# Transformer layer with sparse attention, retention and a routed expert feed-forward

A Trainium2 kernel in raw Bass, and a series of changes to it. Each change is traced through the code, then its result is given.

The kernel projects a normalised input in blocks of up to 512 columns, runs attention and retention, projects back, and sends tokens to 32 experts in teams of four. The sync engine streams expert weights as 24 chunks per team into `ring`, eight slots of 4096 floats whose bytes first serve as `flat`, `idx_buf` and other early buffers; chunks 8 to 10 of the first team go to `extra`. Each slot has a `landed` semaphore that the tensor engine awaits, and `ring_used` tells the sync engine how many chunks have been multiplied. Matmuls complete in program order (the Trainium skill, "TensorE: Matmul & The Clock Gate"), so an increment on the last matmul of a group covers the group. The scalar and vector engines split fp32 operands into high and low parts, apply activations and add the scattered results into `xs`.

## The inputs

The reference program's inputs, by name, type and shape:

~~~text
x: float32 [1, 256, 2048]
norm1_g: float32 [1, 2048]
w_in: float32 [1, 2048, 6736]
q_norm_g: float32 [1, 128]
k_norm_g: float32 [1, 128]
idx_k_ln_w: float32 [1, 64]
idx_k_ln_b: float32 [1, 64]
ret_norm_g: float32 [1, 1024]
w_out: float32 [1, 2048, 2048]
norm2_g: float32 [1, 2048]
w_group: float32 [1, 2048, 4]
w_router: float32 [1, 4, 2048, 8]
w1: float32 [1, 32, 2048, 512]
w3: float32 [1, 32, 2048, 512]
w2: float32 [1, 32, 512, 2048]
~~~

## The kernel

This version passes the check below. Parts that the changes do not touch are left out, as marked.

~~~python
import math
from contextlib import ExitStack
import numpy as np
import concourse.bass as bass
from concourse import mybir
F32 = mybir.dt.float32
F32R = mybir.dt.float32r
I32 = mybir.dt.int32
U32 = mybir.dt.uint32
ALU = mybir.AluOpType
ACT = mybir.ActivationFunctionType
AX = mybir.AxisListType.X
P = 128
SEQ, D = 256, 2048
TH = SEQ // P
C = D // P
CHUNK = 64
HEADS, HD, KV = 8, 128, 2
IH, ID = 16, 64
TOPK = min(256, SEQ // 4)
GROUPS, PER_GROUP = 4, 8
EXPERTS, FF = 32, 512
J = FF // P
EPS = 1e-6
IN_WIDTH = 1024 + 256 + 256 + 1024 + 64 + 16 + 4 * 1024
AQ, AK, AV, IQ, IK, IW, RQ, RK, RV, RG = 0, 1024, 1280, 1536, 2560, 2624, 2640, 3664, 4688, 5712
NB = 512
IN_BLOCKS = ([(IQ, NB), (IQ + NB, 304), (IQ + NB + 304, 288)] + [(AQ, NB), (AQ + NB, NB), (AK, NB)]
             + [(RQ + i * NB, NB) for i in range(8)])
BLOCKS = len(IN_BLOCKS)
SLOTS = 32
TEAM = P // SLOTS
PAIRS = TEAM // 2
WIDE = FF // 2
TEAMS = EXPERTS // TEAM
PASSES = SEQ // SLOTS
SENT, HIDDEN, OFF = -3.0e38, -1.0e38, -1.0e30
BLOCK_UNITS = 8
UNITS_IN = BLOCK_UNITS * BLOCKS
OUT_BLOCKS = D // NB
OUT_ORDER = ([(nb, e) for half in range(2) for nb in range(2) for e in range(4 * half, 4 * half + 4)]
             + [(nb, e) for nb in range(2, OUT_BLOCKS) for e in range(BLOCK_UNITS)])
UNITS = UNITS_IN + len(OUT_ORDER)
FLAT_FREE = 65
OUT_DONE = [UNITS_IN + OUT_ORDER.index((nb, BLOCK_UNITS - 1)) + 1 for nb in range(OUT_BLOCKS)]
RAW = 4
SPLIT = 4
X_PARTS = 4
X_COLS = D // X_PARTS
RING, EXTRA = 8, 3
UP_CHUNKS, DOWN_CHUNKS = 4 * TEAM, 2 * TEAM
TEAM_CHUNKS = UP_CHUNKS + DOWN_CHUNKS
LAST_GROUP = TEAM_CHUNKS - TEAM
LAST_PIECES = [(0, 0, 4), (1, 0, 2), (1, 2, 2)]
STORES = [(0, 2), (2, 1), (3, 1)]
IDENT, BEFORE, ONES, COS, SIN, REL, IOTA = 0, 128, 256, 384, 512, 640, 896
GID = IOTA + SEQ + 8
CONSTS = GID + EXPERTS
SSQ, RSTD, QKS, QKR, MU, VAR, M8, NEG, SUM, RCP, RETS, RETR, EPS_AT, SSQ2, RSTD2, SLOT_RSTD = (
    0, 2, 4, 24, 44, 48, 52, 68, 84, 100, 116, 132, 148, 150, 158, 160)
LOG_GAMMA = [math.log1p(-2.0 ** (-5 - h)) for h in range(HEADS)]
def first_slot(k):
    return (k + EXTRA) % RING
def chunk_slot(k):
    return k % RING
def first_landed(k):
    return 16 * ((k - EXTRA) // RING + 1)
FIRST_FILLS = [1 + sum(k % RING == slot for k in range(RING + EXTRA, TEAM_CHUNKS)) for slot in range(RING)]
def fills(slot):
    return 3 if slot % 2 == 0 else 1
def chunk_landed(k):
    slot = chunk_slot(k)
    before = k // RING if slot % 2 == 0 else 0
    return 16 * (FIRST_FILLS[slot] - fills(slot) + before + 1)
def build(nc, x, norm1_g, w_in, q_norm_g, k_norm_g, idx_k_ln_w, idx_k_ln_b, ret_norm_g, w_out,
          norm2_g, w_group, w_router, w1, w3, w2, consts, out):
    ctx = ExitStack()
    with ctx:
        def sb(name, shape, dt=F32):
            return ctx.enter_context(nc.sbuf_tensor(name, shape, dt))
        def sem(name):
            return ctx.enter_context(nc.semaphore(name))
        base = (nc.sbuf_base + 31) // 32 * 32
        ring = sb("ring", [P, RING, 4096])
        def under_ring(name, at, n, dt=F32, parts=P):
            return nc.alloc_sbuf_tensor_at(name, [parts, n], dt, offset=base + 4 * at)
        FLAT = TH * IN_WIDTH
        flat = under_ring("flat", 0, FLAT)
        idx_buf = under_ring("idx_buf", FLAT, 2048)
# ... lines 90 to 114 left out
        ps = ctx.enter_context(nc.psum_tensor("ps", [P, 8, 512], F32))
# ... lines 116 to 146 left out
        def zhi(c, n=1):
            return zT_half[c // 8][:, c % 8 * SEQ:(c % 8 + n) * SEQ]
        def zlo(c, n=1):
            return zT_half[c // 8][:, 2048 + c % 8 * SEQ:2048 + (c % 8 + n) * SEQ]
        def x2_block(th, nb):
            return xs[:, th, nb * NB:(nb + 1) * NB].rearrange("p (i c) -> p c i", c=C)
        def z_block(th, nb):
            return z[:, th, :].rearrange("p (c i) -> p c i", c=C)[:, :, nb * 32:nb * 32 + 32]
        def mixedT(c, n=1):
            base = (IN_WIDTH if c >= 4 else 0) + (c % 4) * SEQ
            return flat[:, base:base + n * SEQ]
        stage_g = half_buf[:, 1024:1088]
        stage_r = half_buf[:, 1088:1600].rearrange("p (g n) -> p g n", g=GROUPS)
        GATES = EXPERTS + GROUPS
# ... lines 161 to 180 left out
        def hm_lhsT(m, j):
            at = SLOTS * (2 * (m % 2) + j // 2)
            return hm_T[:, 2 * (m // 2) + j % 2, at:at + SLOTS]
# ... lines 184 to 234 left out
        def s(*us):
            return [("s", u, "dve") for u in us]
        def a(kind, *what):
            return [(kind, w, "act") for w in what]
# ... lines 239 to 249 left out
        def freed(n):
            who = uses[n][2]
            signal = {"act": act_freed, "dve": dve_freed, "inner": inner_ready}[who]
            return signal, sum(1 for w in uses[:n + 1] if w[2] == who)
        def bank(kind, what):
            return ps[:, 4 + number[(kind, what)] % 4, :]
        def zT_part(nb, th):
            return zT[:, nb % 2, :, th * P:(th + 1) * P]
        def block_cols(pos):
            return IN_BLOCKS[pos]
        def unit(u):
            if u >= UNITS_IN:
                nb, e = OUT_ORDER[u - UNITS_IN]
                return BLOCKS + nb, (2 * e, 2 * e + 1), NB
            pos, e = u // BLOCK_UNITS, u % BLOCK_UNITS
            return pos, (2 * e, 2 * e + 1), block_cols(pos)[1]
        def split(buf, u):
            return buf[:, (u % SPLIT) * 1024:(u % SPLIT) * 1024 + 2 * unit(u)[2]]
        def raw(u):
            n = 2 * unit(u)[2]
            at = u // 2 % RAW * 2048 + u % 2 * n
            return raw_buf[:, at:at + n]
        def width(th):
            return (th + 1) * P
        block = ctx.enter_context(nc.Block())
        @block.sync
        def _(sp):
            def load_x(i):
                cols = slice(i * X_COLS, (i + 1) * X_COLS)
                sp.dma_start(xs[:, :, cols], x_t[:, :, cols]).then_inc(x_in[i], 16)
            load_x(0)
            sp.dma_start(ident, consts[:, IDENT:IDENT + P]).then_inc(ident_in, 16)
            sp.dma_start(g_rows[:, :], norm1_g.rearrange("l (c p) -> (l c) p", p=P)).then_inc(g1_in, 16)
            def load(k, number, dst=None, signal=None):
                if k < UP_CHUNKS:
                    pair, up, half, m = k // 8, k // 4 % 2, k // 2 % 2, k % 2
                    expert = bass.ds(number * TEAM + 2 * pair + m, 1)
                    src = (w3_v if up else w1_v)[expert, :, half * 4096:(half + 1) * 4096]
                else:
                    half, m = (k - UP_CHUNKS) // TEAM, k % TEAM
                    src = w2_v[bass.ds(number * TEAM + m, 1), half]
                if dst is None:
                    dst, signal = ring[:, chunk_slot(k), :], landed[chunk_slot(k)]
                sp.dma_start(dst, src.rearrange("o p n -> (o p) n")).then_inc(signal, 16)
            def load_matrix(k, number):
                pair, up, m = k // 8, k // 4 % 2, k // 2 % 2
                src = (w3_v if up else w1_v)[bass.ds(number * TEAM + 2 * pair + m, 1)]
                slot = chunk_slot(k)
                sp.dma_start(ring[:, slot:slot + 2, :].rearrange("p a n -> p (a n)"),
                             src.rearrange("o p n -> (o p) n")).then_inc(landed[slot], 16)
            def load_first(k):
                if k < RING:
                    load(k, 0, ring[:, first_slot(k), :], landed[first_slot(k)])
                else:
                    load(k, 0, extra[k - RING][:, 0:4096], extra_landed[k - RING])
            for q in range(UNITS // 2):
                if q == 1:
                    for i in range(1, X_PARTS):
                        load_x(i)
                if q >= RAW:
                    sp.wait_ge(lo_done, 2 * (q - RAW) + 2)
                at = raw_buf[:, q % RAW * 2048:(q % RAW + 1) * 2048]
                if 2 * q >= UNITS_IN:
                    nb, e = OUT_ORDER[2 * q - UNITS_IN]
                    src, c, col, n = w_out_v, 2 * e, nb * NB, NB
                else:
                    col, n = block_cols(q // 4)
                    src, c = w_in_v, q % 4 * 4
                sp.dma_start(at[:, 0:4 * n].rearrange("p (c n) -> p c n", c=4),
                             src[:, c:c + 4, col:col + n]).then_inc(raw_landed[q % RAW], 16)
                if q == FLAT_FREE:
                    sp.wait_ge(bank_full, rt_turned)
                if FLAT_FREE <= q < FLAT_FREE + 4:
                    load_first((q - FLAT_FREE - EXTRA) % RING)
            def matrices(it, number):
                for k in range(0, UP_CHUNKS, 2):
                    sp.wait_ge(ring_used, it * TEAM_CHUNKS + (k + 1 - RING + 1))
                    load_matrix(k, number)
            def team(it, number):
                matrices(it, number)
                for k in range(UP_CHUNKS, TEAM_CHUNKS):
                    sp.wait_ge(ring_used, it * TEAM_CHUNKS + (k - RING + 1))
                    load(k, number)
            def last_team(it):
                matrices(it, TEAMS - 1)
                for k in range(UP_CHUNKS, LAST_GROUP):
                    sp.wait_ge(ring_used, it * TEAM_CHUNKS + (k - RING + 1))
                    load(k, TEAMS - 1)
                for i, (j, n, count) in enumerate(LAST_PIECES):
                    at = j * D + n * NB
                    for m in range(TEAM):
                        k = LAST_GROUP + m
                        if i == 0:
                            sp.wait_ge(ring_used, it * TEAM_CHUNKS + (k - RING + 1))
                        src = w2_v[(TEAMS - 1) * TEAM + m, 1]
                        sp.dma_start(ring[:, chunk_slot(k), at:at + count * NB],
                                     src[:, at:at + count * NB]).then_inc(piece_in[i], 16)
                for n, count in STORES:
                    sp.wait_ge(added, it * 8 + (16 + TH * (n + count)))
                    cols = slice(n * NB, (n + count) * NB)
                    sp.dma_start(out_t[:, :, cols], xs[:, :, cols]).then_inc(stored, 16)
            sp.wait_ge(lo_done, UNITS - 4)
            load_first(1)
            sp.wait_ge(unit_used, UNITS - 4)
            load_first(3)
            sp.wait_ge(lo_done, UNITS)
            load_first(2)
            sp.wait_ge(unit_used, UNITS)
            load_first(4)
            load_first(9)
            sp.wait_ge(logits_done, TH)
            sp.wait_ge(ssq_done, TH + 2 * OUT_BLOCKS)
            load_first(10)
            sp.wait_ge(z_done, 2 * OUT_BLOCKS)
            load_first(8)
            for k in range(RING + EXTRA, TEAM_CHUNKS):
                sp.wait_ge(ring_used, k - RING + 1 if k >= 2 * RING + EXTRA else k - RING - EXTRA + 1)
                load(k, 0)
            with sp.Fori(1, TEAMS - 1) as it:
                team(it, it)
            sp.wait_ge(flag_ready, 1)
            over = sp.value_load(flag[0:1, 0:1], min_val=0, max_val=1)
            with sp.If(over > 0):
                team(TEAMS - 1, TEAMS - 1)
                with sp.Fori(1, PASSES - 1) as pass_:
                    with sp.Fori(0, TEAMS) as number:
                        team(pass_ * TEAMS + number, number)
                with sp.Fori(0, TEAMS - 1) as number:
                    team(number + (PASSES - 1) * TEAMS, number)
                last_team(PASSES * TEAMS - 1)
            with sp.Else():
                last_team(TEAMS - 1)
            sp.wait_ge(stored, 16 * len(STORES))
        @block.gpsimd
        def _(pool):
            pool.wait_ge(z_turned, 8)
            for dst, src in ((gain_q, q_norm_g), (gain_k, k_norm_g), (ln_w, idx_k_ln_w), (ln_b, idx_k_ln_b)):
                pool.dma_start(dst, src.partition_broadcast(P).rearrange("p l n -> p (l n)")).then_inc(gains_in, 16)
            pool.dma_start(gr_rows[:, :], ret_norm_g.rearrange("l (h d) -> (l h) d", d=HD)).then_inc(ret_gain_in, 16)
            pool.dma_start(const[:, P:CONSTS], consts[:, P:CONSTS]).then_inc(const_in, 16)
# ... lines 390 to 398 left out
            for part, blocks in ((RQ, 8), (RK, 10)):
                pool.wait_ge(evacuated, 2 * blocks)
                for th in range(TH):
# ... lines 402 to 410 left out
                    pool.tensor_tensor(v[:, :, 0, :], rot[:, 0], rot[:, 1], ALU.subtract)
                    pool.tensor_tensor(v[:, :, 1, :], rot[:, 2], rot[:, 3], ALU.add).then_inc(rotated, 1)
                    pool.wait_ge(rotated, n)
            pool.wait_ge(ret_ready, 2)
# ... lines 415 to 421 left out
            for nb in range(OUT_BLOCKS):
                for th in range(TH):
                    pool.wait_ge(x2_done, 2 * nb + th + 1)
                    pool.tensor_copy(z_block(th, nb), x2_block(th, nb)).then_inc(z_done, 1)
            pool.wait_ge(z_done, 2 * OUT_BLOCKS)
            pool.wait_ge(ring_used, 3 * TEAM)
            for nb in range(OUT_BLOCKS):
                for th in range(TH):
                    pool.tensor_copy(x2_block(th, nb), z_block(th, nb)).then_inc(acc_ready, 1)
        @block.scalar
        def _(act):
            def norm_root(dst, src, n, signal):
                nc.scalar.activation(dst, src, ACT.Sqrt, bias=st[:, EPS_AT:EPS_AT + 1], scale=1.0 / n).then_inc(signal, 1)
            act.wait_ge(eps_set, 1)
            nc.scalar.activation(st[:, RSTD:RSTD + 1], st[:, EPS_AT:EPS_AT + 1], ACT.Sqrt).then_inc(warmed, 1)
# ... lines 437 to 439 left out
            def round_z(k):
                act.wait_ge(z_turned, k + 1)
                for c in (2 * k, 2 * k + 1):
                    nc.scalar.activation(zhi(c), ps[:, k, c % 2 * 256:(c % 2 + 1) * 256],
                                         ACT.Copy, scale=g_col[:, c:c + 1]).then_inc(zT_hi_done, 1)
            def square_x(th):
                nc.scalar.activation((half_buf, idx_buf)[th][:, :], xs[:, th, :], ACT.Square,
                                     accum_out=st[:, SSQ + th:SSQ + th + 1]).then_inc(ssq_done, 1)
            def round_unit(u):
                act.wait_ge(raw_landed[u // 2 % RAW], 16 * (u // 2 // RAW + 1))
                if u >= SPLIT:
                    act.wait_ge(unit_used, u - SPLIT + 1)
                nc.scalar.copy(split(w_hi, u), raw(u)).then_inc(hi_done, 1)
# ... lines 453 to 459 left out
            def take(kind, what, dst, extra=None, func=None):
# ... lines 461 to 465 left out
                if func is None:
                    nc.scalar.copy(dst, src).then_inc(act_freed, 1)
                else:
                    nc.scalar.activation(dst, src, func).then_inc(act_freed, 1)
            def flat2(ap):
                return ap.rearrange("p c t -> p (c t)")
            dots = [(th, jj, par) for th, jn in ((0, 2), (1, 4)) for jj in range(jn) for par in range(2)]
            def relus(*ns):
                for n in ns:
                    take("dots", dots[n], relu[:, n % 4, :], (relu_read, n - 3) if n >= 4 else None, ACT.Relu)
# ... lines 476 to 484 left out
            def take_pt(*us):
                for u in us:
                    if u >= 2:
                        act.wait_ge(bank_full, number[("o", u - 2)] + 1)
                    take("pt", u, p_t[u % 2][:, 0:2 * width(units[u][0])])
# ... lines 490 to 501 left out
            def square_x2(nb):
                for th in range(TH):
# ... lines 504 to 506 left out
                    nc.scalar.activation(half_buf[:, at:at + NB], xs[:, th, nb * NB:(nb + 1) * NB], ACT.Square,
                                         accum_out=st[:, SSQ2 + i:SSQ2 + i + 1]).then_inc(ssq_done, 1)
                    act.wait_ge(ssq_done, TH + i + 1)
            def copy_zT(nb):
                for th in range(TH):
                    act.wait_ge(z_turned, 8 + 2 * nb + th + 1)
                    nc.scalar.copy(zT_part(nb, th), ps[:, 6 + th, :].rearrange("p (c t) -> p c t", c=4)).then_inc(zT_copied, 1)
            for u in range(UNITS):
# ... lines 515 to 521 left out
                if u == 7:
                    act.wait_ge(ssq_done, TH)
                    act.wait_ge(warmed, 1)
                    norm_root(st[:, RSTD:RSTD + TH], st[:, SSQ:SSQ + TH], D, root_done)
                if u == 11:
                    act.wait_ge(rstd_ready, 1)
                if u % BLOCK_UNITS == 3 and BLOCK_UNITS < u < UNITS_IN + BLOCK_UNITS:
                    evacuate(u // BLOCK_UNITS - 1)
# ... lines 530 to 618 left out
            nc.scalar.activation(st[:, RSTD:RSTD + 1], st[:, EPS_AT:EPS_AT + 1], ACT.Sqrt).then_inc(warmed, 1)
            act.wait_ge(rstd_ready, 2)
            norm_root(st[:, RSTD2:RSTD2 + TH], st[:, RSTD2:RSTD2 + TH], D, root_done)
            def gathered(g, js=range(4)):
# ... lines 623 to 635 left out
            for th in range(TH):
                nc.scalar.activation(small[:, th, 3:4], top8[:, th, 1, 1:2], ACT.Exp, bias=small[:, th, 2:3],
                                     scale=st[:, RSTD2 + th:RSTD2 + th + 1]).then_inc(e_expd, 1)
            gathered(0, (2, 3))
            def slot_rstd(it):
                act.wait_ge(gather_done, it * 4 + 4)
                nc.scalar.copy(st[:, SLOT_RSTD:SLOT_RSTD + PAIRS], ps[:, 7, 0:PAIRS]).then_inc(slot_rstd_ready, 1)
            slot_rstd(0)
            def activate(it):
                act.wait_ge(slot_rstd_ready, it + 1)
                act.wait_ge(ring_used, it * TEAM_CHUNKS + UP_CHUNKS)
                for a in range(PAIRS):
                    cols = slice(a * WIDE, (a + 1) * WIDE)
# ... lines 649 to 657 left out
            def team(it):
                activate(it)
                gathered(it + 1)
                turned(it)
                act.wait_ge(ring_used, it * TEAM_CHUNKS + TEAM_CHUNKS)
                for n in range(4):
                    nc.scalar.copy(y_sb[:, n * NB:(n + 1) * NB], ps[:, 4 + n, :]).then_inc(y_ready, 1)
            def last_team(it):
                activate(it)
                turned(it, more=False)
                for n in range(4):
                    act.wait_ge(y_whole, n + 1)
                    nc.scalar.copy(y_sb[:, n * NB:(n + 1) * NB], ps[:, 4 + n, :]).then_inc(y_ready, 1)
# ... lines 671 to 681 left out
        def _(v):
            order = [0]
            def ordered(ins):
                order[0] += 1
                ins.then_inc(dve_order, 1)
                v.wait_ge(dve_order, order[0])
            V = nc.vector
            V.memset(st[:, EPS_AT:EPS_AT + 1], EPS).then_inc(eps_set, 1)
            v.wait_ge(g_ready, 1)
            def rest_z(k):
                v.wait_ge(zT_hi_done, 2 * k + 2)
                for c in (2 * k, 2 * k + 1):
                    V.scalar_tensor_tensor(zlo(c), ps[:, k, c % 2 * 256:(c % 2 + 1) * 256],
                                           g_col[:, c:c + 1], zhi(c).bitcast(F32), ALU.mult, ALU.subtract).then_inc(zT_lo_done, 1)
            def rest_unit(u):
                v.wait_ge(hi_done, u + 1)
                V.tensor_tensor(split(w_lo, u), raw(u), split(w_hi, u).bitcast(F32), ALU.subtract).then_inc(lo_done, 1)
# ... lines 699 to 701 left out
            def centre_ik():
# ... lines 703 to 707 left out
                ordered(V.tensor_tensor(sq_i, ik, ik, ALU.mult))
                V.tensor_reduce(st[:, MU + 2:MU + 4], sq_i, AX, ALU.add).then_inc(ik_var, 1)
                v.wait_ge(ik_var, 1)
                ordered(V.tensor_scalar(iw, iw, IH ** -0.5 * ID ** -0.5, None, ALU.mult))
            def finish_ik():
# ... lines 713 to 715 left out
                for th in range(TH):
                    ordered(V.scalar_tensor_tensor(ik[:, th], ik[:, th], st[:, VAR + th:VAR + th + 1], ln_w,
                                                   ALU.mult, ALU.mult))
                    V.tensor_tensor(ik_dup[:, th, 0:ID], ik[:, th], ln_b, ALU.add)
                    V.tensor_tensor(ik_dup[:, th, ID:2 * ID], ik[:, th], ln_b, ALU.add).then_inc(index_ready, 1)
                ordered(V.memset(score, 0.0))
            def qk_squares(th):
                v.wait_ge(qk_squared, th + 1)
                V.tensor_reduce(st[:, QKS + heads * th:QKS + heads * (th + 1)],
                                sq[:, th, :].rearrange("p (h d) -> p h d", d=HD), AX, ALU.add).then_inc(qk_ssq, 1)
            def qk_scale(th):
                if th == 0:
# ... lines 728 to 747 left out
            def hide():
                for th in range(TH):
                    w = width(th)
                    last = V.memset(score[0:CHUNK, th, w - CHUNK:w], HIDDEN)
                ordered(last)
# ... lines 753 to 761 left out
            def mask():
                for th in range(TH):
                    w = width(th)
                    last = V.tensor_scalar(bias[:, th, 0:w], score[:, th, 0:w], SENT, OFF, ALU.is_gt, ALU.mult)
                ordered(last)
            def scores(*us):
                for u in us:
# ... lines 769 to 774 left out
                    V.scalar_tensor_tensor(p_u, bank("s", u).rearrange("p (h s) -> p h s", h=2)[:, :, 0:w], HD ** -0.5,
                                           bias[:, th, 0:w].unsqueeze(1).broadcast_to([P, 2, w]),
                                           ALU.mult, ALU.add).then_inc(dve_freed, 1)
                    v.wait_ge(dve_freed, freed(number[("s", u)])[1])
                    m = st[:, NEG + 2 * u:NEG + 2 * u + 2]
# ... lines 780 to 800 left out
            def ret_squares(th):
                v.wait_ge(ret_read, 4)
                V.tensor_reduce(st[:, RETS + 8 * th:RETS + 8 * th + 8], sq_r[:, th, :].rearrange("p (h d) -> p h d", d=HD),
                                AX, ALU.add).then_inc(ret_ssq, 1)
            def ret_scale(th):
                if th == 0:
# ... lines 807 to 812 left out
            def ret_gate(th):
                v.wait_ge(evacuated, TH * BLOCKS)
                V.tensor_tensor(ret[:, th], ret[:, th], rg[:, th], ALU.mult).then_inc(ret_ready, 1)
            def rest_mixed(i):
                v.wait_ge(mix_hi, i + 1)
                V.tensor_tensor(zlo(2 * i, 2), mixedT(2 * i, 2), zhi(2 * i, 2).bitcast(F32),
                                ALU.subtract).then_inc(mix_lo, 1)
# ... lines 820 to 826 left out
            def add_mixed(nb, th):
                xo = xs[:, th, nb * NB:(nb + 1) * NB]
                V.tensor_tensor(xo, xo, ps[:, 2 * (nb % 2) + th, :], ALU.add).then_inc(x2_done, 1)
            def router_weights():
                v.wait_ge(router_in, 80)
                v.wait_ge(g2_in, 32)
                for c0, part in gates_parts:
                    n = part.shape[1]
                    g2 = g2_gate[:, c0:c0 + n].unsqueeze(2)
                    for g in range(GROUPS):
                        V.tensor_tensor(part[:, :, g * 8:g * 8 + 8],
                                        stage_r[:, g].rearrange("p (c n) -> p c n", c=C)[:, c0:c0 + n],
                                        g2.broadcast_to([P, n, PER_GROUP]), ALU.mult)
                    V.tensor_tensor(part[:, :, EXPERTS:GATES], stage_g.rearrange("p (c n) -> p c n", c=C)[:, c0:c0 + n],
                                    g2.broadcast_to([P, n, GROUPS]), ALU.mult)
                v.wait_ge(*freed(number[("rt", 3)]))
                last = V.memset(ps[:, 4:6, GATES:GATES + 4], OFF)
                last.then_inc(router_laid, 1)
            for u in range(UNITS):
                if u < 8:
                    rest_z(u)
                rest_unit(u)
                if u == 8:
                    v.wait_ge(root_done, 1)
                    V.reciprocal(st[:, RSTD:RSTD + TH], st[:, RSTD:RSTD + TH]).then_inc(rstd_ready, 1)
                if u in (110, 111):
                    ret_squares(u - 110)
                if u == 111:
                    for i in range(4):
                        rest_mixed(i)
                if u in (114, 115):
                    ret_scale(u - 114)
                if u in (116, 117):
                    ret_gate(u - 116)
                if u == 120:
                    for k in range(4):
                        rest_rt(k)
                if u == 124:
                    router_weights()
                for nb in range(OUT_BLOCKS - 1):
                    if u == OUT_DONE[nb] + 3:
                        v.wait_ge(unit_used, OUT_DONE[nb])
# ... lines 869 to 916 left out
            def mark(ins):
                order[0] += 1
                ins.then_inc(dve_order, 1)
                return order[0]
            def top(th, a, src):
                n = mark(V.max(top8[:, th, a, :], src))
                v.wait_ge(dve_order, n)
                seen[th] = mark(V.max_index(idx8[:, th, a, :], top8[:, th, a, :], src))
            def top_index(th, a):
                v.wait_ge(dve_order, seen[th])
                seen[th] = mark(V.tensor_copy(idxf[:, th, a, 0:2], idx8[:, th, a, 0:2]))
            def mask_groups(th):
                v.wait_ge(dve_order, seen[th])
                seen[th] = mark(V.tensor_scalar(em[:, th, :], gid, idxf[:, th, 0, 0:1], OFF, ALU.not_equal, ALU.mult))
            def masked_logits(th):
                v.wait_ge(dve_order, seen[th])
                seen[th] = mark(V.tensor_tensor(em[:, th, :], em[:, th, :], ps[:, 4 + th, 0:EXPERTS], ALU.add))
            def group_logits(th):
                v.wait_ge(logits_done, th + 1)
                return ps[:, 4 + th, EXPERTS:EXPERTS + 8]
            def expert_logits(th):
                v.wait_ge(dve_order, seen[th])
                return em[:, th, :]
            top(0, 0, group_logits(0))
            top_index(0, 0)
            mask_groups(0)
            masked_logits(0)
            top(1, 0, group_logits(1))
            top(0, 1, expert_logits(0))
            top_index(1, 0)
            top_index(0, 1)
            mask_groups(1)
            masked_logits(1)
            v.wait_ge(ssq_done, TH + 2 * OUT_BLOCKS)
            V.tensor_reduce(st[:, RSTD2:RSTD2 + TH], st[:, SSQ2:SSQ2 + 2 * OUT_BLOCKS].rearrange("p (b t) -> p t b", t=TH), AX,
                            ALU.add).then_inc(rstd_ready, 1)
            top(1, 1, expert_logits(1))
            top_index(1, 1)
            v.wait_ge(dve_order, seen[1])
            ordered(V.tensor_tensor(oh, iota32.unsqueeze(1).unsqueeze(1).broadcast_to([P, TH, 2, EXPERTS]),
                                    idxf[:, :, 1, 0:2].unsqueeze(3).broadcast_to([P, TH, 2, EXPERTS]), ALU.is_equal))
            V.tensor_tensor(sel, oh[:, :, 0, :], oh[:, :, 1, :], ALU.add).then_inc(sel_ready, 1)
            v.wait_ge(sel_ready, 1)
            v.wait_ge(ranks_done, 1)
            ordered(V.scalar_tensor_tensor(posm, ps[:, 1, 0:2 * EXPERTS].rearrange("p (t e) -> p t e", t=TH), 1.0, sel,
                                           ALU.add, ALU.mult))
            def slots(src, g):
                pass_, number = (g >> 3) & (PASSES - 1), g & (TEAMS - 1)
                it = iota1[:, bass.ds(pass_ * SLOTS, SLOTS)].unsqueeze(1).unsqueeze(1).broadcast_to([P, TH, TEAM, SLOTS])
                col = src[:, :, bass.ds(number * TEAM, TEAM)].unsqueeze(3).broadcast_to([P, TH, TEAM, SLOTS])
                return it, col
            def pick_tokens(g):
                it, col = slots(posm, g)
                V.tensor_tensor(pick_p, col, it, ALU.is_equal).then_inc(pick_ready, 1)
            pick_tokens(0)
            v.wait_ge(root_done, 2)
            V.reciprocal(st[:, RSTD2:RSTD2 + TH], st[:, RSTD2:RSTD2 + TH]).then_inc(rstd_ready, 1)
            v.wait_ge(rstd_ready, 3)
            for th in range(TH):
                V.tensor_scalar(g_in[:, th, :], ps[:, 4 + th, EXPERTS:GATES], r2[th], None, ALU.mult)
                V.tensor_scalar(small[:, th, 0:1], top8[:, th, 0, 0:1], -1.0, r2[th], ALU.mult, ALU.mult)
                V.tensor_scalar(small[:, th, 2:3], top8[:, th, 1, 0:1], -1.0, r2[th], ALU.mult, ALU.mult).then_inc(bias_ready, 1)
            v.wait_ge(totals_done, 1)
            ordered(V.tensor_reduce(small[:, 0, 7:8], ps[:, 6, 0:EXPERTS], AX, ALU.max))
            V.tensor_scalar(flag[:, :], small[:, 0, 7:8], float(SLOTS), None, ALU.is_gt).then_inc(flag_ready, 1)
            v.wait_ge(g_expd, 2)
            v.wait_ge(e_expd, 2)
            ordered(V.tensor_scalar(small[:, :, 4:5], small[:, :, 3:4], 1.0, None, ALU.add))
            ordered(V.tensor_tensor(small[:, :, 4:5], small[:, :, 4:5], small[:, :, 1:2], ALU.mult))
            ordered(V.reciprocal(small[:, :, 5:6], small[:, :, 4:5]))
# ... lines 987 to 999 left out
            def team(it, more=True, scattering=True):
                v.wait_ge(gate_turned, it + 1)
                i, col = slots(posm, it)
                V.tensor_tensor(gate_p, col, i, ALU.is_equal).then_inc(pick_step, 1)
                v.wait_ge(pick_step, it + 1)
                V.tensor_tensor(gate_p, gate_p, slots(comb, it)[1], ALU.mult).then_inc(gate_ready, 1)
                v.wait_ge(gather_done, it * 4 + 4)
                if more:
                    pick_tokens(it + 1)
                if scattering:
                    add_scattered(it)
                for a in range(PAIRS):
                    cols = slice(a * WIDE, (a + 1) * WIDE)
                    v.wait_ge(silu_done, it * PAIRS + (a + 1))
                    last = V.scalar_tensor_tensor(hm[:, cols].rearrange("p (s q) -> p s q", s=2),
                                                  ps[:, 1, cols].rearrange("p (q s) -> p s q", s=2),
                                                  st[:, SLOT_RSTD + a:SLOT_RSTD + a + 1],
                                                  e_sb[:, cols].rearrange("p (q s) -> p s q", s=2), ALU.mult, ALU.mult)
                last.then_inc(hm_ready, 1)
            def add_scattered(it):
                for s in range(8):
                    v.wait_ge(scattered, it * 8 + (s + 1))
                    th, n = s // 4, s % 4
                    xo = xs[:, th, n * NB:(n + 1) * NB]
                    V.tensor_tensor(xo, xo, ps[:, 3 - s % 2, :], ALU.add).then_inc(added, 1)
            def last_team(it):
                team(it, more=False)
                for s in range(8):
                    v.wait_ge(scattered, it * 8 + (8 + s + 1))
                    n, th = s // TH, s % TH
                    xo = xs[:, th, n * NB:(n + 1) * NB]
                    V.tensor_tensor(xo, xo, ps[:, 3 - s % 2, :], ALU.add).then_inc(added, 1)
            team(0, scattering=False)
            v.wait_ge(acc_ready, 2 * OUT_BLOCKS)
            with v.Fori(1, TEAMS - 1) as it:
                team(it)
# ... lines 1036 to 1044 left out
        def _(pe):
# ... lines 1046 to 1091 left out
            def fill(kind, what):
                n = number[(kind, what)]
                if n >= 4:
                    pe.wait_ge(*freed(n - 4))
                return ps[:, 4 + n % 4, :]
# ... lines 1097 to 1102 left out
            def head_pair(part, k):
                return [proj[:, th, part + hh * HD:part + (hh + 1) * HD] for hh in (2 * k, 2 * k + 1) for th in range(TH)]
# ... lines 1105 to 1146 left out
            def ret_scores(*hs):
                for hh in hs:
                    b = fill("rs", hh)
                    mm(b[:, 0:256], rkT[:, hh, 0:P], rqT[:, hh, :], start=True, stop=True)
                    mm(b[:, 256:384], rkT[:, hh, P:2 * P], rqT[:, hh, P:2 * P], start=True, stop=True).then_inc(bank_full, 1)
            def retain(*ks):
                for k in ks:
                    b = fill("ro", k)
# ... lines 1155 to 1171 left out
            def gates(c):
                c0, part = gates_parts[c >= gates_parts[1][0]]
                return part[:, c - c0, :]
# ... lines 1175 to 1263 left out
            def gather(g, j):
                if j == 3:
                    pe.wait_ge(rstd_ready, 3)
                    for m in range(TEAM):
                        for h in range(2):
                            part = slice(SLOTS * (2 * (m % 2) + h), SLOTS * (2 * (m % 2) + h + 1))
                            for th in range(TH):
                                mm(ps[part, 7, m // 2:m // 2 + 1], pick_p[:, th, m, :], st[:, RSTD2 + th:RSTD2 + th + 1],
                                   start=(th == 0), stop=(th == TH - 1))
                for c in range(4 * j, 4 * j + 4):
                    for th in range(TH):
                        last = mm(ps[:, 2 + j % 2, (c % 4) * P:(c % 4 + 1) * P], z[:, th, c * P:(c + 1) * P],
                                  pick_p[:, th].rearrange("p e s -> p (e s)"), start=(th == 0), stop=(th == TH - 1))
                last.then_inc(gather_done, 1)
            def scatter(it):
                pe.wait_ge(y_ready, it * 4 + 4)
                pe.wait_ge(gate_T_ready, it + 1)
                for s in range(8):
                    if s >= 2:
                        pe.wait_ge(added, it * 8 + (8 + s - 1))
                    th, n = s // 4, s % 4
                    mm(ps[:, 3 - s % 2, :], gate_T[:, th * P:(th + 1) * P], y_sb[:, n * NB:(n + 1) * NB],
                       start=True, stop=True).then_inc(scattered, 1)
            def landed_first(k):
                if k < RING:
                    pe.wait_ge(landed[first_slot(k)], 16)
                    return ring[:, first_slot(k), :]
                if k < RING + EXTRA:
                    pe.wait_ge(extra_landed[k - RING], 16)
                    return extra[k - RING][:, 0:4096]
                pe.wait_ge(landed[chunk_slot(k)], first_landed(k))
                return ring[:, chunk_slot(k), :]
            def landed_now(it, k):
                pe.wait_ge(landed[chunk_slot(k)], it * (16 * fills(chunk_slot(k))) + chunk_landed(k))
                return ring[:, chunk_slot(k), :]
            def up(it, pair, up, half, here=None):
                if here:
                    w = [here(8 * pair + 4 * up + 2 * half + m) for m in range(2)]
                elif half == 0:
                    w = [landed_now(it, 8 * pair + 4 * up + 2 * m) for m in range(2)]
                else:
                    w = [ring[:, chunk_slot(8 * pair + 4 * up + 2 * m + 1), :] for m in range(2)]
                for cc in range(8):
                    c = 8 * half + cc
                    if pair == up == 0 and cc % 4 == 0:
                        pe.wait_ge(h_e_ready, it * 4 + (c // 4 + 1))
                    for m in range(2):
                        slots = slice(SLOTS * (2 * pair + m), SLOTS * (2 * pair + m + 1))
                        for h in range(2):
                            part = slice(SLOTS * (2 * m + h), SLOTS * (2 * m + h + 1))
                            last = mm(ps[part, up, pair * WIDE:(pair + 1) * WIDE], h_e[:, c, slots],
                                      w[m][:, cc * NB + h * WIDE:cc * NB + (h + 1) * WIDE],
                                      start=(c == 0), stop=(c == C - 1))
                if here:
                    last.then_inc(ring_used, 2)
                elif half == 1:
                    last.then_inc(ring_used, 4)
            def ups(it):
                for up_ in range(2):
                    for half in range(2):
                        up(it, 0, up_, half)
                scatter(it)
                for up_ in range(2):
                    for half in range(2):
                        up(it, 1, up_, half)
            def turn_hm(it):
                pe.wait_ge(hm_ready, it + 1)
                for j in range(J):
                    last = nc.tensor.transpose(ps[:, 2, j * P:(j + 1) * P], hm[:, j * P:(j + 1) * P], ident)
                last.then_inc(hm_turned, 1)
            def turn_gate(it):
                pe.wait_ge(gate_ready, it + 1)
# ... lines 1336 to 1338 left out
                last.then_inc(gate_turned, 1)
            def down(it, halves, here=None):
                for half in halves:
                    ks = [UP_CHUNKS + TEAM * half + m for m in range(TEAM)]
                    w = [here(k) if here else landed_now(it, k) for k in ks]
                    for j in (2 * half, 2 * half + 1):
                        for n in range(4):
                            for m in range(TEAM):
                                part = slice(SLOTS * m, SLOTS * (m + 1))
                                last = mm(ps[part, 4 + n, :], hm_lhsT(m, j),
                                          w[m][:, j % 2 * D + n * NB:j % 2 * D + (n + 1) * NB],
                                          start=(j == 0), stop=(j == J - 1))
                    last.then_inc(ring_used, TEAM)
            def first_team():
                pe.wait_ge(pick_ready, 1)
                pe.wait_ge(z_done, TH * OUT_BLOCKS)
                for j in range(2):
                    gather(0, j)
# ... lines 1357 to 1365 left out
            def team(it):
                ups(it)
                pe.wait_ge(added, it * 8 + 16)
                between(it)
            def between(it, here=None):
                pe.wait_ge(pick_ready, it + 2)
                for j in range(4):
# ... lines 1373 to 1380 left out
            def last_team(it):
                ups(it)
                pe.wait_ge(added, it * 8 + 16)
                turn_hm(it)
                turn_gate(it)
                pe.wait_ge(hm_T_ready, it + 1)
                down(it, (0,))
                pe.wait_ge(gate_T_ready, it + 2)
                for i, (j, n0, count) in enumerate(LAST_PIECES):
                    pe.wait_ge(piece_in[i], 16 * TEAM)
                    for n in range(n0, n0 + count):
                        for m in range(TEAM):
                            part = slice(SLOTS * m, SLOTS * (m + 1))
                            at = j * D + n * NB
                            last = mm(ps[part, 4 + n, :], hm_lhsT(m, 2 + j),
                                      ring[:, chunk_slot(LAST_GROUP + m), at:at + NB], start=False, stop=(j == 1))
                        if j == 1:
                            last.then_inc(y_whole, 1)
                    if j == 0:
                        continue
                    for n in range(n0, n0 + count):
                        pe.wait_ge(y_ready, it * 4 + (4 + n + 1))
                        for th in range(TH):
                            s = TH * n + th
                            if s >= 2:
                                pe.wait_ge(added, it * 8 + (16 + s - 1))
                            mm(ps[:, 3 - s % 2, :], gate_T[:, th * P:(th + 1) * P], y_sb[:, n * NB:(n + 1) * NB],
                               start=True, stop=True).then_inc(scattered, 1)
# ... lines 1409 to 1436 left out
NAMES = ["x", "norm1_g", "w_in", "q_norm_g", "k_norm_g", "idx_k_ln_w", "idx_k_ln_b", "ret_norm_g", "w_out",
         "norm2_g", "w_group", "w_router", "w1", "w3", "w2"]
def kernel(**inputs):
# ... lines 1440 to 1444 left out
    args = [nc.dram_tensor(name, a.shape, F32, kind="ExternalInput").ap() for name, a in arrays.items()]
    out = nc.dram_tensor("out_dram", [1, SEQ, D], F32, kind="ExternalOutput").ap()
# ... lines 1447 to 1450 left out
~~~

## The check

Each version is built for the chip and then run in the instruction-level simulator with its race detector on. The run must end, and the outputs must be finite and agree with the reference within bounds. A version can fail by a data race (a PSUM bank conflict among them), a semaphore race, a deadlock, NaN or inf, wrong values, a read of memory that it has not written, or a refusal by the build. The simulator fills memory that was never written with NaN and refuses most reads of bytes that still belong to an earlier tile.

## Change 1, to the kernel above

~~~diff
--- before.py
+++ after.py
@@ -320,7 +320,7 @@
                 if q == FLAT_FREE:
                     sp.wait_ge(bank_full, rt_turned)
                 if FLAT_FREE <= q < FLAT_FREE + 4:
-                    load_first((q - FLAT_FREE - EXTRA) % RING)
+                    load_first(q - FLAT_FREE)
             def matrices(it, number):
                 for k in range(0, UP_CHUNKS, 2):
                     sp.wait_ge(ring_used, it * TEAM_CHUNKS + (k + 1 - RING + 1))
@@ -349,13 +349,13 @@
                     cols = slice(n * NB, (n + count) * NB)
                     sp.dma_start(out_t[:, :, cols], xs[:, :, cols]).then_inc(stored, 16)
             sp.wait_ge(lo_done, UNITS - 4)
-            load_first(1)
+            load_first(4)
             sp.wait_ge(unit_used, UNITS - 4)
-            load_first(3)
+            load_first(6)
             sp.wait_ge(lo_done, UNITS)
-            load_first(2)
+            load_first(5)
             sp.wait_ge(unit_used, UNITS)
-            load_first(4)
+            load_first(7)
             load_first(9)
             sp.wait_ge(logits_done, TH)
             sp.wait_ge(ssq_done, TH + 2 * OUT_BLOCKS)
~~~

The change makes `sp` load the first eight ring chunks as 0 to 3 from `FLAT_FREE` on and 4, 6, 5, 7 later, with `first_slot` unchanged. Two things are to be checked: whether each `landed` wait in `landed_first` still matches its slot's fill count, and whether every slot that `load_first` writes overlays only buffers whose last use the preceding wait covers.

`first_slot(k)` stays `(k + EXTRA) % RING`, and `landed_first` waits for 16 on `landed[first_slot(k)]`. The calls name chunks 0, 1, 2, 3, 4, 6, 5 and 7 once each, so every slot gets one first fill and the counts match.

`flat` and `idx_buf` end at float 13472 + 2048 = 15520, inside slots 0 to 3, the slots the kernel loads behind `sp.wait_ge(bank_full, rt_turned)`. At q = 65 to 68 the calls now write slots 3, 4, 5 and 6. The kernel holds slot 4 back until `lo_done` is 140. `rest_unit` raises `lo_done` after reading `raw`; 140 retires units up to 139, hence raw quarters 0 and 1, whose 2 * 2048 floats make one slot. That wait and that size imply that slot 4 lies on them.

At q = 66 the highest `lo_done` that `sp` has awaited is 126. The q = 64 load into quarter 0, units 128 and 129, is not covered, and the Trainium skill ("DMA: Bandwidth & Descriptors") gives two writes on one queue no order. Chunk 1's write races with it. Slots 6 and 7 also lose their `unit_used` waits, but are written later.

Verdict: it fails with a data race.

Result: the version failed with a data race.

~~~text
RaceCondition: Single-core race (core 0)
WRITE(ring) without proper synchronization with prior op WRITE(raw_buf_53) that updates raw_landed0 to 272, but this WRITE only waited on raw_landed0 >= 256. Both are SDMA packets (numbered per (queue, engine) ring, over the whole run, in the order their producers registered them): prior is packets on HWDGE queue of SP (qSPDynamicHW) engines 0,1,2,3,4,5,6,7,8,9,10,11,12,13,14,15 (#70 on engine 0); current is packets on HWDGE queue of SP (qSPDynamicHW) engines 0,1,2,3,4,5,6,7,8,9,10,11,12,13,14,15 (#74 on engine 0): same ring (engine 0), but no packet from #70 up to (not including) #74 carries  [cut]
[cut]
~~~

## Change 2, to the kernel above

~~~diff
--- before.py
+++ after.py
@@ -59,19 +59,10 @@
 SSQ, RSTD, QKS, QKR, MU, VAR, M8, NEG, SUM, RCP, RETS, RETR, EPS_AT, SSQ2, RSTD2, SLOT_RSTD = (
     0, 2, 4, 24, 44, 48, 52, 68, 84, 100, 116, 132, 148, 150, 158, 160)
 LOG_GAMMA = [math.log1p(-2.0 ** (-5 - h)) for h in range(HEADS)]
-def first_slot(k):
-    return (k + EXTRA) % RING
 def chunk_slot(k):
-    return k % RING
-def first_landed(k):
+    return (k - EXTRA) % RING
+def chunk_landed(k):
     return 16 * ((k - EXTRA) // RING + 1)
-FIRST_FILLS = [1 + sum(k % RING == slot for k in range(RING + EXTRA, TEAM_CHUNKS)) for slot in range(RING)]
-def fills(slot):
-    return 3 if slot % 2 == 0 else 1
-def chunk_landed(k):
-    slot = chunk_slot(k)
-    before = k // RING if slot % 2 == 0 else 0
-    return 16 * (FIRST_FILLS[slot] - fills(slot) + before + 1)
 def build(nc, x, norm1_g, w_in, q_norm_g, k_norm_g, idx_k_ln_w, idx_k_ln_b, ret_norm_g, w_out,
           norm2_g, w_group, w_router, w1, w3, w2, consts, out):
     ctx = ExitStack()
@@ -291,15 +282,9 @@
                 if dst is None:
                     dst, signal = ring[:, chunk_slot(k), :], landed[chunk_slot(k)]
                 sp.dma_start(dst, src.rearrange("o p n -> (o p) n")).then_inc(signal, 16)
-            def load_matrix(k, number):
-                pair, up, m = k // 8, k // 4 % 2, k // 2 % 2
-                src = (w3_v if up else w1_v)[bass.ds(number * TEAM + 2 * pair + m, 1)]
-                slot = chunk_slot(k)
-                sp.dma_start(ring[:, slot:slot + 2, :].rearrange("p a n -> p (a n)"),
-                             src.rearrange("o p n -> (o p) n")).then_inc(landed[slot], 16)
             def load_first(k):
                 if k < RING:
-                    load(k, 0, ring[:, first_slot(k), :], landed[first_slot(k)])
+                    load(k, 0, ring[:, k, :], landed[k])
                 else:
                     load(k, 0, extra[k - RING][:, 0:4096], extra_landed[k - RING])
             for q in range(UNITS // 2):
@@ -320,19 +305,13 @@
                 if q == FLAT_FREE:
                     sp.wait_ge(bank_full, rt_turned)
                 if FLAT_FREE <= q < FLAT_FREE + 4:
-                    load_first((q - FLAT_FREE - EXTRA) % RING)
-            def matrices(it, number):
-                for k in range(0, UP_CHUNKS, 2):
-                    sp.wait_ge(ring_used, it * TEAM_CHUNKS + (k + 1 - RING + 1))
-                    load_matrix(k, number)
+                    load_first(q - FLAT_FREE)
             def team(it, number):
-                matrices(it, number)
-                for k in range(UP_CHUNKS, TEAM_CHUNKS):
+                for k in range(TEAM_CHUNKS):
                     sp.wait_ge(ring_used, it * TEAM_CHUNKS + (k - RING + 1))
                     load(k, number)
             def last_team(it):
-                matrices(it, TEAMS - 1)
-                for k in range(UP_CHUNKS, LAST_GROUP):
+                for k in range(LAST_GROUP):
                     sp.wait_ge(ring_used, it * TEAM_CHUNKS + (k - RING + 1))
                     load(k, TEAMS - 1)
                 for i, (j, n, count) in enumerate(LAST_PIECES):
@@ -349,13 +328,13 @@
                     cols = slice(n * NB, (n + count) * NB)
                     sp.dma_start(out_t[:, :, cols], xs[:, :, cols]).then_inc(stored, 16)
             sp.wait_ge(lo_done, UNITS - 4)
-            load_first(1)
+            load_first(4)
             sp.wait_ge(unit_used, UNITS - 4)
-            load_first(3)
+            load_first(6)
             sp.wait_ge(lo_done, UNITS)
-            load_first(2)
+            load_first(5)
             sp.wait_ge(unit_used, UNITS)
-            load_first(4)
+            load_first(7)
             load_first(9)
             sp.wait_ge(logits_done, TH)
             sp.wait_ge(ssq_done, TH + 2 * OUT_BLOCKS)
@@ -1286,23 +1265,19 @@
                        start=True, stop=True).then_inc(scattered, 1)
             def landed_first(k):
                 if k < RING:
-                    pe.wait_ge(landed[first_slot(k)], 16)
-                    return ring[:, first_slot(k), :]
+                    pe.wait_ge(landed[k], 16)
+                    return ring[:, k, :]
                 if k < RING + EXTRA:
                     pe.wait_ge(extra_landed[k - RING], 16)
                     return extra[k - RING][:, 0:4096]
-                pe.wait_ge(landed[chunk_slot(k)], first_landed(k))
+                pe.wait_ge(landed[chunk_slot(k)], chunk_landed(k))
                 return ring[:, chunk_slot(k), :]
             def landed_now(it, k):
-                pe.wait_ge(landed[chunk_slot(k)], it * (16 * fills(chunk_slot(k))) + chunk_landed(k))
+                pe.wait_ge(landed[chunk_slot(k)], it * (16 * TEAM_CHUNKS // RING) + chunk_landed(k))
                 return ring[:, chunk_slot(k), :]
             def up(it, pair, up, half, here=None):
-                if here:
-                    w = [here(8 * pair + 4 * up + 2 * half + m) for m in range(2)]
-                elif half == 0:
-                    w = [landed_now(it, 8 * pair + 4 * up + 2 * m) for m in range(2)]
-                else:
-                    w = [ring[:, chunk_slot(8 * pair + 4 * up + 2 * m + 1), :] for m in range(2)]
+                ks = [8 * pair + 4 * up + 2 * half + m for m in range(2)]
+                w = [here(k) if here else landed_now(it, k) for k in ks]
                 for cc in range(8):
                     c = 8 * half + cc
                     if pair == up == 0 and cc % 4 == 0:
~~~

The change replaces whole-matrix ring loads by one load per chunk, with one slot rotation, `(k - EXTRA) % RING`, and one landing count for all teams. Two things are to be checked: whether `chunk_slot` and `chunk_landed` name the right slot and fill across the step from first to later teams, and whether `ring_used`, still raised by 4 in `up`, lets every per-chunk load proceed safely.

In the first team chunk k < 8 fills slot k, chunks 11 to 18 fill slots 0 to 7, and 19 to 23 fill slots 0 to 4. `chunk_landed` gives 32 for chunk 11 and 48 for chunk 19, the second and third fills of slot 0. Each team adds 16 * 24 // 8 = 48. Team 1's chunk 0 takes slot 5, filled twice so far, and waits for 48 + 0; chunk 3 takes slot 0 and waits for 64, its fourth fill. Since 24 is a multiple of 8, later teams repeat this. First loads reach slots 0 to 3, 4, 6, 5, 7 behind the same waits that guarded those slots.

Chunks 11 to 18 replace chunk k - 11 and wait for k - 10. Numbered across teams, every later load G replaces chunk G - 8 and waits for `ring_used` at G - 7. Matmuls complete in program order, so a count of n means n chunks are read. When a group of four starts at chunk g the count is g, which admits loads up to g + 7, past the group's g + 3. No circle forms.

Verdict: it passes the check.

Result: the version passed the check.

## Change 3, to the kernel above

~~~diff
--- before.py
+++ after.py
@@ -331,8 +331,7 @@
                     sp.wait_ge(ring_used, it * TEAM_CHUNKS + (k - RING + 1))
                     load(k, number)
             def last_team(it):
-                matrices(it, TEAMS - 1)
-                for k in range(UP_CHUNKS, LAST_GROUP):
+                for k in range(LAST_GROUP):
                     sp.wait_ge(ring_used, it * TEAM_CHUNKS + (k - RING + 1))
                     load(k, TEAMS - 1)
                 for i, (j, n, count) in enumerate(LAST_PIECES):
~~~

The change makes `last_team` on `sp` load its up chunks one by one with `load`, instead of in pairs through `matrices`. Two things are to be checked: whether each ring slot that `up` reads holds the expert and half that it multiplies, and whether the `landed` counts that `landed_now` waits for cover every transfer into the slots read.

`load` takes `k // 2 % 2` as half and `k % 2` as m, so slots 0 to 3 hold (half 0, m 0), (half 0, m 1), (half 1, m 0), (half 1, m 1). `up` reads the `load_matrix` layout: slots 0 and 2 for half 0, slots 1 and 3 for half 1. Slot 2 is multiplied as m 1's first half but holds m 0's second. Those wrong values surface only in the outputs, after the fault below.

Half 0 waits for chunks 0 and 2. Half 1 takes `ring[:, chunk_slot(8 * pair + 4 * up + 2 * m + 1), :]` with no wait. Chunk 1 left before chunk 2 over the same 16 engines, and by the Trainium skill ("DMA: Bandwidth & Descriptors") a semaphore increment lands after its engine's earlier writes, so slot 1 is covered.

Chunk 3 left after chunk 2. With `it` 7, `landed[3]` has had `FIRST_FILLS[3]` = 3 increments plus one for each of teams 1 to 6, nine in all; chunk 3 brings the tenth, and nothing awaits it before the m = 1 matmul reads slot 3. Later, `down` would accept chunks 1 and 3 as 17 and 19.

Verdict: it fails with a data race.

Result: the version failed with a data race.

~~~text
RaceCondition: Single-core race (core 0)
READ(ring) without proper synchronization with prior op WRITE(ring) that updates landed3 to 160, but this READ only waited on landed3 >= 144. The prior op is SDMA packets on HWDGE queue of SP (qSPDynamicHW) engines 0,1,2,3,4,5,6,7,8,9,10,11,12,13,14,15 (#201 on engine 0).
Prior Instruction I-716 :  SP DMACopy wait:S[ring_used]>=164 out=[dt.float32@ring_set+12288:[[32768, 128], [1, 4096]]] in=[dt.float32@w1_dram_set+30412800:[[8192, 128], [1, 4096]]] queue=qSPDynamicHW mode=Copy oob_is_err=True cce_op=AluOpType.bypass single_packet=False ant_dge_precooked=True  update:S[landed3]+=16
[cut]
~~~

## Change 4, on top of change 2

~~~diff
--- before.py
+++ after.py
@@ -1289,10 +1289,7 @@
                             last = mm(ps[part, up, pair * WIDE:(pair + 1) * WIDE], h_e[:, c, slots],
                                       w[m][:, cc * NB + h * WIDE:cc * NB + (h + 1) * WIDE],
                                       start=(c == 0), stop=(c == C - 1))
-                if here:
-                    last.then_inc(ring_used, 2)
-                elif half == 1:
-                    last.then_inc(ring_used, 4)
+                last.then_inc(ring_used, 2)
             def ups(it):
                 for up_ in range(2):
                     for half in range(2):
~~~

The change makes `up` raise `ring_used` by 2 after every half in all teams, where later teams raised it by 4 after the second half. Two things are to be checked: whether the chunks counted at each half are those whose slots the `sp` loads then overwrite, and whether the totals that other `ring_used` waits expect are still reached only after the matmuls they stand for.

`ks`, in the version it starts from, gives a half the chunks 8 * pair + 4 * up + 2 * half and the next one. `ups` walks the halves from (0, 1) to (14, 15), and `down` follows with 16 to 19 and 20 to 23. The increment sits on a half's last matmul and matmuls complete in program order, so a count of n always means the first n chunks are read. Numbered across teams, load G, from chunk 19 on, refills the slot of chunk G - 8 and waits for G - 7; an odd target among the up chunks passes at the next even count, after that chunk and its neighbour. A half starting at chunk c finds the count at c, while its loads need c - 7 and c - 6, so no circle forms.

Eight halves raise 16, so `activate`'s `it * TEAM_CHUNKS + UP_CHUNKS` is met only by pair 1's last half. `down` adds 4 + 4, which makes 24 for the scalar engine's wait in `team`. `last_team`'s pieces wait for 13 to 16 beyond `it * TEAM_CHUNKS`, covering chunks 12 to 15, whose slots 1 to 4 they refill. Calls with `here` already raised 2.

Verdict: it passes the check.

Result: the version passed the check.
